# A change to a kernel

A Trainium2 kernel in raw Bass. Each change is traced through the code before it is run; then its result is given, and at the end why.

## The inputs

From the reference program:

~~~python
D_MODEL = 1024
BATCH = 1
SEQ = 256
DEPTH = 2
N_MIXERS = 2
N_CONV = (DEPTH + 1) // 2
N_NSA = DEPTH // 2
CONV_WIDTH = 31
HEAD_DIM = 64
N_HEADS = D_MODEL // HEAD_DIM
N_KV = 4
GROUP = N_HEADS // N_KV
CMP_BLOCK = 32
CMP_STRIDE = 16
CMP_HIDDEN = 256
SLC_BLOCK = 64
N_SEL = 16
WINDOW = 512
Q_BLOCK = 32
ROPE_THETA = 10000.0
NSA_IN = N_HEADS * HEAD_DIM + 6 * N_KV * HEAD_DIM + 3 * N_HEADS
N_GROUPS = 4
EXPERTS_PER_GROUP = 8
N_EXPERTS = N_GROUPS * EXPERTS_PER_GROUP
EXPERT_TOPK = 2
D_EXPERT = 512
EXPERT_BLOCK = 256
PLE_DIM = 256
EPS = 1e-6
NEG = -1e30
kernel_name = "hybrid_conv_nsa_hmoe_ple"
_drawn_inputs = setup_inputs
def setup_inputs(seed: int = 0) -> dict:
    key = jax.random.key(seed)
    ks = iter(jax.random.split(key, 40))
    D, F = D_MODEL, D_EXPERT
    def nrm(shape, fan_in):
        return jax.random.normal(next(ks), shape, jnp.float32) * (fan_in ** -0.5)
    def gain(shape):
        return 1.0 + 0.02 * jax.random.normal(next(ks), shape, jnp.float32)
    def small(shape, s=0.02):
        return s * jax.random.normal(next(ks), shape, jnp.float32)
    x = jax.random.normal(next(ks), (BATCH, SEQ, D), jnp.float32)
    p = jax.random.normal(next(ks), (DEPTH, BATCH, SEQ, PLE_DIM), jnp.float32)
    offset = jax.random.randint(next(ks), (BATCH, 1), 0, 1024, dtype=jnp.int32)
    positions = (offset + jnp.arange(SEQ, dtype=jnp.int32)[None, :]).astype(jnp.int32)
    return {
        "x": x, "p": p, "positions": positions,
        "g_mix": gain((DEPTH, D)), "g_ffn": gain((DEPTH, D)), "g_ple": gain((DEPTH, D)),
        "conv_w_pw1": nrm((N_CONV, D, 2 * D), D), "conv_b_pw1": small((N_CONV, 2 * D)),
        "conv_w_dw": nrm((N_CONV, CONV_WIDTH, D), CONV_WIDTH), "conv_b_dw": small((N_CONV, D)),
        "conv_ln_g": gain((N_CONV, D)), "conv_ln_b": small((N_CONV, D)),
        "conv_w_pw2": nrm((N_CONV, D, D), D), "conv_b_pw2": small((N_CONV, D)),
        "nsa_w_in": nrm((N_NSA, D, NSA_IN), D),
        "nsa_q_norm": gain((N_NSA, HEAD_DIM)), "nsa_k_norm": gain((N_NSA, 3, HEAD_DIM)),
        "nsa_cmp_pe": small((N_NSA, 2, CMP_BLOCK, HEAD_DIM), 0.1),
        "nsa_cmp_w1": nrm((N_NSA, 2, CMP_BLOCK * HEAD_DIM, CMP_HIDDEN), CMP_BLOCK * HEAD_DIM),
        "nsa_cmp_w2": nrm((N_NSA, 2, CMP_HIDDEN, HEAD_DIM), CMP_HIDDEN),
        "nsa_w_out": nrm((N_NSA, N_HEADS * HEAD_DIM, D), N_HEADS * HEAD_DIM),
        "moe_w_rg": nrm((DEPTH, D, N_GROUPS), D), "moe_b_rg": small((DEPTH, N_GROUPS), 0.01),
        "moe_w_re": nrm((DEPTH, D, N_EXPERTS), D), "moe_b_re": small((DEPTH, N_EXPERTS), 0.01),
        "moe_w_gate": nrm((DEPTH, N_EXPERTS, D, F), D), "moe_w_up": nrm((DEPTH, N_EXPERTS, D, F), D),
        "moe_w_down": nrm((DEPTH, N_EXPERTS, F, D), F),
        "ple_w_proj": nrm((DEPTH, PLE_DIM, D), PLE_DIM), "ple_w_gate": nrm((DEPTH, D, D), D),
    }
def setup_inputs(seed=0):
    import zlib
    import numpy as np
    out = dict(_drawn_inputs(seed))
    spreads = {}
    factors = {'g_ple': 8.0, 'nsa_q_norm': 8.0, 'nsa_k_norm': 8.0, 'moe_b_rg': 2.769, 'moe_b_re': 4.107}
    for name, (base, spread) in spreads.items():
        noise = np.random.default_rng([zlib.crc32(name.encode()), seed]).standard_normal(out[name].shape)
        drawn = base * np.exp(spread * noise) if base else spread * noise
        out[name] = __import__('jax').numpy.asarray(drawn.astype(out[name].dtype))
    for name, factor in factors.items():
        out[name] = (out[name] * factor).astype(out[name].dtype)
    return out
~~~

## The kernel

This version passes the check below. Parts that the changes do not touch are left out, as marked.

~~~python
from contextlib import ExitStack
import numpy as np
import concourse.bass as bass
from concourse import mybir
ALU = mybir.AluOpType
ACT = mybir.ActivationFunctionType
F32 = mybir.dt.float32
I32 = mybir.dt.int32
AX = mybir.AxisListType
P = 128
DEPTH = 2
D = 1024
T = 256
NT = T // P
KD = D // P
TAPS = 31
HEADS, DH, NKV = 16, 64, 4
CMP_STRIDE, CMP_BLOCK, CMP_HID = 16, 32, 256
NC_ = T // CMP_STRIDE - 1
# ... lines 20 to 23 left out
EPS = 1e-6
# ... lines 25 to 32 left out
SCALE = DH ** -0.5
# ... lines 34 to 39 left out
def build(nc, x, p, positions, g_mix, g_ffn, g_ple, conv_w_pw1, conv_b_pw1, conv_w_dw, conv_b_dw,
# ... lines 41 to 43 left out
    with ExitStack() as ctx:
        def sb(name, shape, dt=F32):
            return ctx.enter_context(nc.sbuf_tensor(name, shape, dt))
        def sem(name):
            return ctx.enter_context(nc.semaphore(name))
        PS = ctx.enter_context(nc.psum_tensor("PS", [P, 8, 512], F32))
# ... lines 50 to 54 left out
        ppw = sb("ppw", [P, 4096])
# ... lines 56 to 72 left out
        def carve(n):
            a = off[0]
            off[0] += n
            assert off[0] <= 4480, off[0]
            return A[:, a:a + n]
# ... lines 78 to 101 left out
        rt_mem, rt_off = A[:, xfree[0]:xfree[1]], [0]
        def rt(n):
            rt_off[0] += n
            assert rt_off[0] <= xfree[1] - xfree[0]
            return rt_mem[:, rt_off[0] - n:rt_off[0]]
        R = rt(72).rearrange("p (t e) -> p t e", t=2)
        dg = rt(8).rearrange("p (t e) -> p t e", t=2)
        eg = rt(8).rearrange("p (t e) -> p t e", t=2)
        cg = rt(8).rearrange("p (t e) -> p t e", t=2)
        og = rt(8).rearrange("p (t e) -> p t e", t=2)
        lm = rt(64).rearrange("p (t e) -> p t e", t=2)
        dd = rt(64).rearrange("p (t e) -> p t e", t=2)
        O1 = rt(64).rearrange("p (t e) -> p t e", t=2)
        O2 = rt(64).rearrange("p (t e) -> p t e", t=2)
        Cc = rt(64).rearrange("p (t e) -> p t e", t=2)
        cnt = rt(32)
        ext = rt(32)
        sm = rt(32).rearrange("p (n t) -> p n t", t=2)
        off[0] = 0
        sq = ppw[:, 0:1536]
        wgate3 = ppw[:, 1536:1920].rearrange("p (k c) -> p k c", k=KD)
        rot_tmp = ppw[:, 2048:3072]
        tcos = ppw[:, 3072:3840].rearrange("p (t f m e) -> p t f m e", t=2, f=2, m=3)
        gn = ppw[:, 3840:4096].rearrange("p (m e) -> p m e", m=4)
# ... lines 126 to 132 stand in the diff
        mx = carve(2 * 8).rearrange("p (b n) -> p b n", b=2)
        nmx = carve(2 * 8).rearrange("p (b n) -> p b n", b=2)
        sme = carve(2 * 8).rearrange("p (b n) -> p b n", b=2)
        fac = carve(2 * 8).rearrange("p (b n) -> p b n", b=2)
        cst = carve(32 * 3).rearrange("p (n m) -> p n m", n=3)
        mka = carve(2 * NC_).rearrange("p (t n) -> p t n", t=2)
# ... lines 139 to 145 stand in the diff
        h1T = carve(2 * 128).rearrange("p (c n) -> p c n", c=2)
        kcx = carve(64 * 4).rearrange("p (n e) -> p n e", n=4)
        tcc = carve(128 + 64 * 3)
        mcol = carve(8)
        off[0] = 0
        sgm = [carve(256) for _ in range(2)]
        mu = carve(256)
        var = carve(256)
        wdw = carve(8 * TAPS).rearrange("p (c w) -> p c w", c=8)
        accb = [carve(256) for _ in range(2)]
        prow = carve(384)
        dgb = carve(2 * PE_TAPS * P).rearrange("p (b i q) -> p b i q", b=2, i=PE_TAPS)
        pac = [ppw[:, 2304:2560], ppw[:, 2560:2816]]
        ptm = ppw[:, 2816:3072]
        bpw2 = carve(1024)[0:1, :]
        wdw_rows = ppw[0:TAPS, 3072:4096]
        posi = sb("posi", [P, 4], I32)
        pp = ppw[:, 0:2048].rearrange("p (t d) -> p t d", t=NT)
        wproj = ppw[:, 2048:4096].rearrange("p (c d) -> p c d", c=2)
        pin = ppw[:, 0:512].rearrange("p (t d) -> p t d", t=NT)
        pT2 = eqr
        def w_gu(s):
            return ring[:, s, 0:8192].rearrange("p (g k f) -> p g k f", g=2, k=8)
        def w_dn(s):
# ... lines 170 to 179 left out
        S = ring[:, 1, :]
# ... lines 181 to 188 left out
        Pc = S[:, 2048:3072].rearrange("p (t n e) -> p t n e", t=2, n=16)
# ... lines 190 to 192 left out
        qT = hn[:, :, :].rearrange("p t (k q) -> p (t k) q", q=T)
        kT = xnT[:, :, :].rearrange("p (s g) q -> p s g q", s=2)
        x_in, vec_in, misc_in, p_in = sem("x_in"), sem("vec_in"), sem("misc_in"), sem("p_in")
        pw1_in = [sem(f"pw1_in{i}") for i in range(4)]
        w2_in = [sem(f"w2_in{i}") for i in range(2)]
        ple_in = [sem(f"ple_in{i}") for i in range(2)]
        proj_in = sem("proj_in")
        att_in, gate_in, mask_ok, c_bld = sem("att_in"), sem("gate_in"), sem("mask_ok"), sem("c_bld")
        tap_mm, dg_ok, ptap_ok, root_in, root_ok = sem("tap_mm"), sem("dg_ok"), sem("ptap_ok"), sem("root_in"), sem("root_ok")
        x_bld = sem("x_bld")
        pe_step, pool_step = sem("pe_step"), sem("pool_step")
        in_in = [sem(f"in_in{i}") for i in range(5)]
        gu_in = [sem(f"gu_in{i}") for i in range(2)]
        dn_in = [sem(f"dn_in{i}") for i in range(2)]
        out_st = sem("out_st")
        c_pool, c_dve, c_act = sem("c_pool"), sem("c_dve"), sem("c_act")
        const_ok = sem("const_ok")
        vtr, vec_ok = sem("vtr"), sem("vec_ok")
        h_dve, h_act = sem("h_dve"), sem("h_act")
        ssq_ok, var_ok, rs_ok, hn_dve, hn_act, tr_ok = sem("ssq_ok"), sem("var_ok"), sem("rs_ok"), sem("hn_dve"), sem("hn_act"), sem("tr_ok")
        xt_dve, xt_act = sem("xt_dve"), sem("xt_act")
        pw1_mm, sig_ok, glu_ok, conv_ok, lnmm, ln_c, ln_sq, ln_r, silu_ok, out_mm = [
            sem(s) for s in ("pw1_mm", "sig_ok", "glu_ok", "conv_ok", "lnmm", "ln_c", "ln_sq",
                             "ln_r", "silu_ok", "out_mm")]
        ptr, pT_ok, pp_mm, pp_ok = sem("ptr"), sem("pT_ok"), sem("pp_mm"), sem("pp_ok")
        rt_mm, rt_d, rt_e, rt_c, rt_pf, rt_s, rt_row, row_dve, row_act, tab_ok = [
            sem(s) for s in ("rt_mm", "rt_d", "rt_e", "rt_c", "rt_pf", "rt_s", "rt_row", "row_dve",
                             "row_act", "tab_ok")]
        sel_ok, wT_ok, wT_free = sem("sel_ok"), sem("wT_ok"), sem("wT_free")
        ga_mm, xg_ok, xt_mm, xgT_ok = sem("ga_mm"), sem("xg_ok"), sem("xt_mm"), sem("xgT_ok")
        gu_mm, sil_ok, h_ok, ht_mm, hT_ok, y_mm, y_ok = [
            sem(s) for s in ("gu_mm", "sil_ok", "h_ok", "ht_mm", "hT_ok", "y_mm", "y_ok")]
        slot_free = sem("slot_free")
        XN = ("x_sel", "x_ga", "x_xg", "x_xt", "x_xgT", "x_gu", "x_sil", "x_h", "x_ht", "x_hT", "x_y", "x_ysb", "x_done", "x_wT")
        X = {n: sem(n) for n in XN}
        pl_mm, pl_sig, pl_mul = sem("pl_mm"), sem("pl_sig"), sem("pl_mul")
        xp_mm, xp_ok, xpt_mm, xpt_ok, B_ok = sem("xp_mm"), sem("xp_ok"), sem("xpt_mm"), sem("xpt_ok"), sem("B_ok")
        kv_mm, kv_dve, kv_act, gate_mm, gate_ok, q_mm = (sem("kv_mm"), sem("kv_dve"), sem("kv_act"), sem("gate_mm"),
                                                         sem("gate_ok"), sem("q_mm"))
        trig_ok, sin_ok = sem("trig_ok"), sem("sin_ok")
        sq_ok, sq_used, rot_ok = sem("sq_ok"), sem("sq_used"), sem("rot_ok")
        s_sclv = sem("s_sclv")
# ... lines 235 to 241 stand in the diff
            sem(s) for s in ("s_mm", "s_max", "s_exp", "s_fac", "s_scl", "t_mm", "pt_dve", "pt_act", "o_mm",
                             "o_ok")]
        block = ctx.enter_context(nc.Block())
        @block.sync
        def _(sp):
            def cols(w, n):
                return w.rearrange("(k p) n -> p k n", p=P)[:, :, 512 * n:512 * (n + 1)]
            def expert(L, e, s):
                for g, w in enumerate((moe_w_gate, moe_w_up)):
                    sp.dma_start(ring[:, s, 4096 * g:4096 * (g + 1)].rearrange("p (j r) -> p j r", j=4),
                                 w[L, e].rearrange("(j p c) f -> p j (c f)", j=4, c=2)).then_inc(gu_in[s], 16)
                sp.dma_start(ring[:, s, 8192:12288].rearrange("p (f r) -> p f r", f=2),
                             moe_w_down[L, e].rearrange("(f p c) d -> p f (c d)", f=2, c=2)).then_inc(dn_in[s], 16)
            def experts(L):
                with sp.Fori(1, NE // 2) as it:
                    for s in range(2):
                        sp.wait_ge(slot_free, it * 2 + (s - 1 + NE * L))
                        expert(L, it * 2 + s, s)
            def embeddings(L):
                sp.dma_start(pin, p[L, 0].rearrange("(t q) d -> q t d", q=P)).then_inc(p_in, 16)
                sp.dma_start(wproj, ple_w_proj[L].rearrange("(c p) d -> p c d", p=P)).then_inc(proj_in, 16)
            for t in range(NT):
                sp.dma_start(h[:, t, :], x[0, t * P:(t + 1) * P, :]).then_inc(x_in, 16)
            for r, v in ((ROW_MIX, g_mix), (ROW_FFN, g_ffn), (ROW_PLE, g_ple), (ROW_BPW1, conv_b_pw1),
# ... lines 266 to 294 left out
            for m, v in enumerate((nsa_q_norm[0:1, :], nsa_k_norm[0, 1:2, :], nsa_k_norm[0, 2:3, :], nsa_k_norm[0, 0:1, :])):
                sp.dma_start(gn[:, m, :], v.broadcast_to([P, DH])).then_inc(att_in, 16)
            sp.dma_start(invb, inv_freq.broadcast_to([P, DH // 2])).then_inc(att_in, 16)
# ... lines 298 to 327 left out
        def _(pe):
# ... lines 329 to 445 left out
            def moe(L):
# ... lines 447 to 502 left out
                with pe.Fori(0, NE // 2) as it:
                    for s in range(2):
# ... lines 505 to 525 left out
                        with pe.If(more > 0):
                            with pe.Fori(0, more) as r:
                                c = before + r + 1
                                pe.wait_ge(X["x_sel"], c)
                                pe.wait_ge(xgT_ok, gi)
                                gather(xsel).then_inc(X["x_ga"], 1)
                                pe.wait_ge(X["x_xg"], c)
                                xg_T().then_inc(X["x_xt"], 1)
                                pe.wait_ge(X["x_xgT"], c)
                                gate_up(s, xxgT).then_inc(X["x_gu"], 1)
                                pe.wait_ge(X["x_h"], c)
                                h_T().then_inc(X["x_ht"], 1)
                                pe.wait_ge(X["x_hT"], c)
                                down(s).then_inc(X["x_y"], 1)
                                pe.wait_ge(X["x_wT"], c)
                                pe.wait_ge(X["x_ysb"], c)
                                scatter(xwT).then_inc(X["x_done"], 1)
# ... lines 543 to 549 left out
            pe.sem_inc(X["x_done"], 1)
# ... lines 551 to 564 left out
            pe.wait_ge(gate_in, 16)
            for t in range(NT):
                for k in range(KD):
                    i = pe.matmul(PS[:, 6, 64 * t:64 * t + 48], xnT[:, k, t * P:(t + 1) * P], wgate3[:, k, :],
                                  start=(k == 0), stop=(k == KD - 1))
            i.then_inc(gate_mm, 1)
            pe.wait_ge(xp_ok, 2)
            for s in range(2):
                for g in range(NKV):
                    i = pe.transpose(PS[:, s, g * P:(g + 1) * P], xp[:, s, g, :, :].rearrange("p u e -> p (u e)"), ident[:, :])
                i.then_inc(xpt_mm, 1)
            for s in range(2):
                i = pe.transpose(PS[:, 7, 16 * s:16 * s + 16], pei[0:16, s, :], ident[0:16, 0:16])
            i.then_inc(xpt_mm, 1)
            pe.wait_ge(kv_dve, 4)
            pe.wait_ge(kv_act, 4)
            for t in range(NT):
                for n in range(2):
                    pe.wait_ge(in_in[n], 16)
                    tokens_out(dense(R0[2] if n == 0 else WB[0]), 2 + 2 * n + t, t, q_mm)
            for s in range(2):
                pe.wait_ge(w2_in[s], 32)
                pe.wait_ge(B_ok, s + 1)
                w1 = (WB[1] if s == 0 else WB[2]).rearrange("p (j n) -> p j n", j=16)
# ... lines 589 to 595 stand in the diff
                for c in range(2):
                    i = pe.transpose(PS[:, 0, 256 + 64 * c:256 + 64 * c + 60], h1v[s][0:60, c * P:(c + 1) * P], ident[0:60, 0:60])
                i.then_inc(c1_t, 1)
                pe.wait_ge(c1_T, s + 1)
                if s == 0:
                    for c in range(2):
                        i = pe.matmul(PS[0:60, 0, 0:64], h1T[:, c, 0:60], w2c[:, 0, c, :], start=(c == 0), stop=(c == 1))
                else:
                    for c in range(2):
                        for g in range(4):
                            for q in range(4):
# ... lines 607 to 625 stand in the diff
                        hp = 2 * b + kk
# ... lines 627 to 646 stand in the diff
                    pe.wait_ge(s_max, 9 * hp - 1)
                else:
                    pe.wait_ge(sc_d, 1)
                for t in range(NT):
                    for i_ in range(2):
                        r = slice(64 * i_, 64 * i_ + 64)
                        i = pe.matmul(PS[:, 2 * t + i_, 0:256 * (t + 1)], qT[r, hp, t * P:(t + 1) * P],
                                      kT[r, :, g, 0:P * (t + 1)], start=True, stop=True)
                i.then_inc(s_mm, 1)
            def probs_T(hp):
                pe.wait_ge(s_scl, 2 * (hp + 1))
                pe.wait_ge(s_sclv, hp + 1)
                if hp > 0:
                    pe.wait_ge(pt_dve, hp)
                    pe.wait_ge(pt_act, 2 * hp)
                for n in range(12):
                    i_, s, q = n // 6, (n // 3) % 2, n % 3
                    src = Pb[:, hp % 2, i_, 128 * s:128 * s + 128] if q == 0 else \
                        Pb[:, hp % 2, i_, 256 + 256 * s + 128 * (q - 1):256 + 256 * s + 128 * q]
                    i = pe.transpose(PS[:, 4 + n // 4, (n % 4) * P:(n % 4 + 1) * P], src, ident[:, :])
                    if n % 4 == 3:
                        i.then_inc(t_mm, 1)
            def pv(hp):
                g = hp // 2
# ... lines 671 to 681 left out
                for i_ in range(2):
                    hd = 2 * hp + i_
                    r = slice(32 * (hd % 4), 32 * (hd % 4) + NC_)
# ... lines 685 to 689 left out
            for t in range(NT):
                for c in range(4):
                    i = pe.transpose(PS[:, 4 + c // 2, (2 * (c % 2) + t) * P:(2 * (c % 2) + t + 1) * P], Pc[:, t, 4 * c:4 * c + 4, :], ident[:, :])
# ... lines 693 to 706 left out
        def _(pool):
            g = nc.gpsimd
            own = [0]
            def link(i):
                own[0] += 1
                i.then_inc(c_pool, 1)
                pool.wait_ge(c_pool, own[0])
# ... lines 714 to 728 left out
            def rsqrt(n, x):
                pool.wait_ge(var_ok, n)
                g.tensor_tensor(x, x, nhalf[0:x.shape[0], 0:1].broadcast_to(list(x.shape)), ALU.pow).then_inc(rs_ok, 1)
# ... lines 732 to 746 left out
            def moe(L):
# ... lines 748 to 754 left out
                with pool.Fori(0, NE // 2) as it:
                    for s in range(2):
# ... lines 757 to 767 left out
                        with pool.If(more > 0):
# ... lines 769 to 771 left out
                            with pool.Fori(0, more) as r:
                                c = before + r
                                pool.wait_ge(X["x_done"], c + 1)
# ... lines 775 to 779 left out
                                build_block(xcur32, xcurc, xsel, xwT, x_bld, c * 5 + 2, X["x_sel"], X["x_wT"])
# ... lines 781 to 803 left out
            link(g.memset(mka, 0.0))
            link(g.memset(mk1, 1.0))
            for t in range(NT):
                for m, f in ((mka, NEG), (mk1, 0.0)):
                    link(g.affine_select(out=m[:, t, :], in_=m[:, t, :], compare_op=ALU.is_ge, fill=f,
                                         base=t * P - (CMP_BLOCK - 1), pattern=[[-CMP_STRIDE, NC_]], channel_multiplier=1))
            g.memset(mcol[:, 2:3], 0.0).then_inc(mask_ok, 1)
            rsqrt(5, mcol[0:60, 1:2])
# ... lines 812 to 820 left out
        def _(act):
            own = [0]
            def link(i):
                own[0] += 1
                i.then_inc(c_act, 1)
                act.wait_ge(c_act, own[0])
            def norm(a, row):
# ... lines 828 to 835 left out
                act.wait_ge(rs_ok, (1, 2, 3, 4, 6, 7)[a])
# ... lines 837 to 853 left out
            for g in range(NKV):
                fill2(posi[NC_ * g:NC_ * (g + 1), 2:3],
# ... lines 856 to 878 left out
            def moe(L):
# ... lines 880 to 882 left out
                nc.scalar.copy(pT2, PS[:, 5, :].rearrange("p (c q) -> p c q", c=2)).then_inc(pT_ok, 1)
                act.wait_ge(rt_d, 2 * L + 1)
                nc.scalar.activation(eg, dg, ACT.Exp).then_inc(rt_e, 1)
                for n in range(2):
                    for t in range(NT):
                        act.wait_ge(pp_mm, 4 * L + 2 * n + t + 1)
                        nc.scalar.copy(pp[:, t, 512 * n:512 * (n + 1)], PS[:, 2 * n + t, :]).then_inc(pp_ok, 1)
# ... lines 890 to 892 left out
                nc.scalar.copy(wrow, PS[:, 7, :].rearrange("p (a q) -> p a q", a=2)).then_inc(row_act, 1)
                g0 = (NE + 1) * L
                act.wait_ge(ga_mm, g0 + 1)
                nc.scalar.copy(xg, PS[:, BGX, 0:Q4]).then_inc(xg_ok, 1)
                act.wait_ge(tab_ok, L + 1)
                with act.Fori(0, NE // 2) as it:
                    for s in range(2):
# ... lines 900 to 904 left out
                        nc.scalar.copy(xg, PS[:, BGX, 0:Q4]).then_inc(xg_ok, 1)
                        act.wait_ge(y_mm, n)
                        nc.scalar.copy(ysb, PS[:, BY, 0:Q4]).then_inc(y_ok, 1)
# ... lines 908 to 910 left out
                        with act.If(more > 0):
                            with act.Fori(0, more) as r:
                                c = before + r + 1
                                act.wait_ge(X["x_ga"], c)
                                nc.scalar.copy(xg, PS[:, BGX, 0:Q4]).then_inc(X["x_xg"], 1)
                                act.wait_ge(X["x_gu"], c)
                                nc.scalar.activation(gs[64:128, :], PS[0:64, BGU, 0:256], ACT.Silu).then_inc(X["x_sil"], 1)
                                act.wait_ge(X["x_y"], c)
                                nc.scalar.copy(ysb, PS[:, BY, 0:Q4]).then_inc(X["x_ysb"], 1)
                act.wait_ge(slot_free, NE * (L + 1))
                for j in (1, 3):
                    nc.scalar.copy(h[:, :, Q4 * j:Q4 * (j + 1)],
# ... lines 923 to 934 left out
            moe(0)
            norm(3, ROW_MIX + 8)
            for u in range(2):
                act.wait_ge(xp_mm, u + 1)
                nc.scalar.copy(xp[:, :, :, u, :], PS[:, u, :].rearrange("p (s g e) -> p s g e", s=2, g=4)).then_inc(xp_ok, 1)
            for s in range(2):
                for t in range(NT):
                    act.wait_ge(kv_dve, 2 * s + t + 1)
                    nc.scalar.copy(vv[:, t, s, :], PS[:, 2 + 2 * s + t, 256:512]).then_inc(kv_act, 1)
            act.wait_ge(gate_mm, 1)
            nc.scalar.activation(gt, PS[:, 6, 0:128].rearrange("p (t c) -> p t c", t=2)[:, :, 0:48], ACT.Sigmoid).then_inc(gate_ok, 1)
            def squares_and_root(i, t, lo, n):
                if i:
                    act.wait_ge(sq_used, i)
                nc.scalar.activation(sq[:, 0:64 * n].rearrange("p (m e) -> p m e", m=n), raw[:, t, lo:lo + n, :], ACT.Square).then_inc(sq_ok, 1)
                act.wait_ge(root_in, i + 2)
                nc.scalar.activation(ssn[:, 24:24 + n], ssn[:, 24:24 + n], ACT.Sqrt).then_inc(root_ok, 1)
            for t in range(NT):
                squares_and_root(t, t, 16, 8)
            for t in range(NT):
                for n in range(2):
                    act.wait_ge(q_mm, 2 * t + n + 1)
                    nc.scalar.copy(raw[:, t, 8 * n:8 * n + 8, :],
                                   PS[:, 2 + 2 * n + t, :].rearrange("p (m e) -> p m e", m=8)).then_inc(c_act, 1)
# ... lines 959 to 981 stand in the diff
                act.wait_ge(s_max, 8 * (hp + 1) + (hp + 1))
                if hp >= 2:
                    act.wait_ge(s_fac, hp - 1)
                for i_ in range(2):
                    for t in range(NT):
                        for s in range(2):
                            n = 4 * i_ + 2 * t + s
                            v = Pb[:, hp % 2, i_, 256 * t + 128 * (t + 1) * s:256 * t + 128 * (t + 1) * (s + 1)]
                            nc.scalar.activation(v, v, ACT.Exp, scale=SCALE, bias=nmx[:, hp % 2, n:n + 1],
                                                 accum_out=sme[:, hp % 2, n:n + 1]).then_inc(s_exp, 1)
            exps(0)
            for c in range(1):
# ... lines 994 to 1006 stand in the diff
        @block.vector
        def _(dve):
            v = nc.vector
            own = [0]
            def link(i):
                own[0] += 1
                i.then_inc(c_dve, 1)
                dve.wait_ge(c_dve, own[0])
            def bc(ap, dims):
                return ap.broadcast_to(dims)
            def norm(a, row):
                if a > 0 and H_ACT[a]:
                    dve.wait_ge(h_act, H_ACT[a])
                if a > 0:
                    dve.wait_ge(h_dve, H_DVE[a])
                link(v.tensor_tensor_reduce(xnT[:, :, :].rearrange("p k q -> p (k q)")[:, 0:D], h[:, 0, :], h[:, 0, :], 1.0, 0.0,
                                            ALU.mult, ALU.add, rstd[:, 0, 0:1]))
                dve.wait_ge(ssq_ok, a + 1)
                v.tensor_scalar(rstd[:, 1, :], rstd[:, 0, :], 1.0 / D, EPS, ALU.mult, ALU.add).then_inc(var_ok, 1)
                dve.wait_ge(rs_ok, (1, 2, 3, 4, 6, 7)[a])
                v.tensor_scalar(hn[:, 0, :], h[:, 0, :], rstd[:, 1, 0:1], None, ALU.mult).then_inc(hn_dve, 1)
                if a == 0:
                    first_columns()
# ... lines 1030 to 1078 left out
            v.tensor_scalar(var, PS[:, 7, 0:T], 1.0 / D, EPS, ALU.mult, ALU.add).then_inc(root_in, 1)
# ... lines 1080 to 1089 left out
            def first_of(vals, mx_, onehot, idx, n, d):
                link(v.tensor_reduce(mx_, vals, AX.X, ALU.max))
                link(v.tensor_tensor(d, vals, bc(mx_.unsqueeze(2), [P, 2, n]), ALU.subtract))
                link(v.tensor_scalar(onehot, d, 0.0, -BIGI, ALU.is_equal, ALU.mult))
                link(v.tensor_tensor(onehot, onehot, bc(iot[:, 0:n].unsqueeze(1), [P, 2, n]), ALU.add))
                link(v.tensor_reduce(idx, onehot, AX.X, ALU.min))
                link(v.tensor_tensor(onehot, onehot, bc(idx.unsqueeze(2), [P, 2, n]), ALU.is_equal))
            def xgT_copy(dst, L):
                gain = g8[:, :, 4 * L:4 * L + 4].rearrange("p c j -> p j c").unsqueeze(3)
                return v.tensor_tensor(dst.rearrange("p (j c) s -> p j c s", c=2),
                                       PS[:, BGX, Q4:Q4 + 256].rearrange("p (c j s) -> p j c s", c=2, j=4),
                                       bc(gain, [P, 4, 2, SLOTS]), ALU.mult)
# ... lines 1102 to 1105 left out
            def moe(L):
# ... lines 1107 to 1111 left out
                link(v.tensor_reduce(sm[:, 0, :], lg, AX.X, ALU.max))
                v.tensor_tensor(dg, lg, bc(sm[:, 0, :].unsqueeze(2), [P, 2, NG]), ALU.subtract).then_inc(rt_d, 1)
                dve.wait_ge(rt_d, 2 * L + 1)
                link(v.tensor_scalar(og, dg, 0.0, -BIGI, ALU.is_equal, ALU.mult))
                link(v.tensor_tensor(og, og, bc(iot[:, 0:NG].unsqueeze(1), [P, 2, NG]), ALU.add))
                link(v.tensor_reduce(sm[:, 1, :], og, AX.X, ALU.min))
                link(v.tensor_tensor(og, og, bc(sm[:, 1, :].unsqueeze(2), [P, 2, NG]), ALU.is_equal))
                link(v.tensor_scalar(cg, og, -1.0, -NEG, ALU.add, ALU.mult))
                for t in range(NT):
                    grp = [P, NG, NEG_E]
                    link(v.tensor_tensor(lm[:, t, :].rearrange("p (g e) -> p g e", g=NG), le[:, t, :].rearrange("p (g e) -> p g e", g=NG),
                                         bc(og[:, t, :].unsqueeze(2), grp), ALU.mult))
                    link(v.tensor_tensor(lm[:, t, :].rearrange("p (g e) -> p g e", g=NG), lm[:, t, :].rearrange("p (g e) -> p g e", g=NG),
                                         bc(cg[:, t, :].unsqueeze(2), grp), ALU.add))
# ... lines 1126 to 1131 left out
                link(v.tensor_reduce(sm[:, 8, :], eg, AX.X, ALU.add))
# ... lines 1133 to 1139 left out
                for s, (O, ix) in enumerate(((O1, 5), (O2, 7))):
                    link(v.tensor_tensor(dd, pf, O, ALU.mult))
                    link(v.tensor_reduce(sm[:, 10, :], dd, AX.X, ALU.add))
# ... lines 1143 to 1168 left out
                with dve.Fori(0, NE // 2) as it:
                    for s in range(2):
# ... lines 1171 to 1181 left out
                        with dve.If(more > 0):
                            with dve.Fori(0, more) as r:
                                c = before + r + 1
                                dve.wait_ge(X["x_xt"], c)
                                xgT_copy(xxgT, L).then_inc(X["x_xgT"], 1)
                                dve.wait_ge(X["x_sil"], c)
                                hmul().then_inc(X["x_h"], 1)
                                dve.wait_ge(X["x_ht"], c)
                                hT_copy().then_inc(X["x_hT"], 1)
# ... lines 1191 to 1214 left out
            def trig_args():
# ... lines 1216 to 1220 left out
                for rows, dst, k, pos in ((P, trig[:, 0], trk[:, 0], posf[:, 0:1]), (P, trig[:, 1], trk[:, 1], posf[:, 1:2]),
                                          (60, tc2, kc2, posf[0:60, 2:3])):
                    v.tensor_scalar(dst, bc(invb[0:rows, :].unsqueeze(1), [rows, 2, DH // 2]), pos, None, ALU.mult).then_inc(c_dve, 1)
# ... lines 1224 to 1233 left out
            def gain_tables(dst, tr, gains, n):
                def g(lo):
                    x = gains[:, lo:lo + 32]
                    return bc(x.unsqueeze(1), [P, n, 32]) if n else x
# ... lines 1238 to 1251 left out
            ktab = tcc[0:60, 64:192].rearrange("p (f e) -> p f e", f=2)
# ... lines 1253 to 1259 left out
            for s in range(2):
                v.tensor_copy(xpT[:, s, :, :], PS[:, s, :].rearrange("p (g m) -> p g m", g=4)).then_inc(xpt_ok, 1)
                dve.wait_ge(xpt_ok, s + 1)
                for b in range(2):
                    x3 = xpT[:, s, :, 8 * b:8 * b + 8 * NC_].rearrange("p g (n j) -> p j g n", j=8)
                    i = v.tensor_tensor(Bc[:, s, 8 * b:8 * b + 8, :, :], x3,
                                        bc(peT[:, s, 8 * b:8 * b + 8].unsqueeze(2).unsqueeze(3), [P, 8, NKV, NC_]), ALU.add)
                i.then_inc(B_ok, 1)
            for i_, (t, lo, n) in enumerate(((0, 16, 8), (1, 16, 8), (0, 0, 16), (1, 0, 16))):
                dve.wait_ge(sq_ok, i_ + 1)
                v.tensor_reduce(ssn[:, 0:n], sq[:, 0:64 * n].rearrange("p (m e) -> p m e", m=n), AX.X, ALU.add).then_inc(sq_used, 1)
                dve.wait_ge(sq_used, i_ + 1)
                v.tensor_scalar(ssn[:, 24:24 + n], ssn[:, 0:n], 1.0 / DH, EPS, ALU.mult, ALU.add).then_inc(root_in, 1)
                dve.wait_ge(root_ok, i_ + 2)
                link(v.reciprocal(ssn[:, 24:24 + n], ssn[:, 24:24 + n]))
                x_ = raw[:, t, lo:lo + n, :]
                link(v.tensor_tensor(x_, x_, bc(ssn[:, 24:24 + n].unsqueeze(2), [P, n, 64]), ALU.mult))
                for m, lo2, nn in (((0, 0, 16),) if lo == 0 else ((1, 16, 4), (2, 20, 4))):
                    x_ = raw[:, t, lo2:lo2 + nn, :]
                    tA = bc(tcos[:, t, 0, m, :].unsqueeze(1), [P, nn, 64])
                    dst = rotq[:, t, :, :] if m == 0 else rotk[:, t, 4 * (m - 1):4 * m, 0, :]
                    tmp = rot_tmp[:, 0:64 * nn].rearrange("p (m e) -> p m e", m=nn)
                    v.tensor_tensor(dst, x_, tA, ALU.mult).then_inc(c_dve, 1)
                    for f in range(2):
                        i = v.tensor_tensor(tmp[:, :, 32 * f:32 * f + 32], x_[:, :, 32 * (1 - f):32 * (1 - f) + 32],
                                            bc(tcos[:, t, 1, m, 32 * f:32 * f + 32].unsqueeze(1), [P, nn, 32]), ALU.mult)
                        i.then_inc(c_dve, 1)
                    own[0] += 3
                    dve.wait_ge(c_dve, own[0])
                    if m > 0:
                        link(v.tensor_tensor(rotk[:, t, 4 * (m - 1):4 * m, 1, :], dst, tmp, ALU.add))
                    link(v.tensor_tensor(dst, dst, tmp, ALU.add))
                if lo == 0:
                    v.memset(mcol[:, 3 + t:4 + t], 0.0).then_inc(rot_ok, 1)
# ... lines 1294 to 1299 stand in the diff
                link(v.tensor_tensor(t1, xx, xx, ALU.mult))
                link(v.tensor_scalar(t1, t1, 0.044715, 1.0, ALU.mult, ALU.add))
# ... lines 1302 to 1340 stand in the diff
            link(v.tensor_reduce(cst[:, 0, :], pc3, AX.X, ALU.max))
            v.tensor_tensor(pc3, pc3, bc(cst[:, 0, :].unsqueeze(2), [P, 32, NC_]), ALU.subtract).then_inc(sc_d, 1)
            def maxes(hp):
                dve.wait_ge(s_mm, hp + 1)
                if hp >= 2:
                    dve.wait_ge(t_mm, 3 * (hp - 1))
                for i_ in range(2):
                    for t in range(NT):
                        for s in range(2):
                            n = 4 * i_ + 2 * t + s
                            w = 128 * (t + 1)
                            mk = cmask[:, 1, :] if t == 0 else cmask[:, :, :].rearrange("p a b -> p (a b)")
                            v.tensor_tensor_reduce(Pb[:, hp % 2, i_, 256 * t + w * s:256 * t + w * (s + 1)],
                                                   PS[:, 2 * t + i_, w * s:w * (s + 1)], mk, 1.0, NEG, ALU.add, ALU.max,
                                                   mx[:, hp % 2, n:n + 1]).then_inc(s_max, 1)
                dve.wait_ge(s_max, 9 * hp + 8)
                v.tensor_scalar(nmx[:, hp % 2, :], mx[:, hp % 2, :], -SCALE, None, ALU.mult).then_inc(s_max, 1)
            def factors(hp):
                dve.wait_ge(s_exp, 8 * (hp + 1))
                if hp == 0:
                    dve.wait_ge(gate_ok, 1)
                link(v.reciprocal(sme[:, hp % 2, :], sme[:, hp % 2, :]))
                for i_ in range(2):
                    hd = 2 * hp + i_
# ... lines 1365 to 1378 left out
            link(v.tensor_reduce(cst[:, 1, :], pc3, AX.X, ALU.add))
            link(v.reciprocal(cst[:, 2, :], cst[:, 1, :]))
            dve.wait_ge(gate_ok, 1)
            link(v.tensor_tensor(cst[:, 2, :].rearrange("p (t n) -> p t n", t=2), cst[:, 2, :].rearrange("p (t n) -> p t n", t=2),
                                 gt.rearrange("p t (n b) -> p t n b", b=3)[:, :, :, 0], ALU.mult))
            link(v.tensor_tensor(pc3, pc3, bc(cst[:, 2, :].unsqueeze(2), [P, 32, NC_]), ALU.mult))
            v.tensor_tensor(Pc[:, :, :, 0:NC_], Pc[:, :, :, 0:NC_], bc(mk1.unsqueeze(2), [P, 2, 16, NC_]), ALU.mult).then_inc(sc_p, 1)
# ... lines 1386 to 1407 left out
def kernel(**inputs):
# ... lines 1409 to 1415 left out
    half = DH // 2
# ... lines 1417 to 1423 left out
~~~

## The check

Each version is built for the chip and then run in the instruction-level simulator with its race detector on. The run must end, and the outputs must be finite and agree with the reference within bounds. A version can fail by a data race, a semaphore race, a deadlock, NaN or inf, wrong values, a read of memory that it has not written, or a refusal by the build. The simulator fills memory that was never written with NaN and refuses most reads of bytes that still belong to an earlier tile.

## Change 1, to the kernel above

~~~diff
--- before.py
+++ after.py
@@ -126,7 +126,7 @@
         invb = carve(DH // 2)
         trig = carve(128).rearrange("p (t f e) -> p t f e", t=2, f=2)
         trk = carve(128).rearrange("p (t f e) -> p t f e", t=2, f=2)
-        trg = carve(128).rearrange("p (t f e) -> p t f e", t=2, f=2)
+        kcB = carve(128).rearrange("p (g u n) -> p g u n", g=NKV, u=2)
         posf = carve(4)
         gt = carve(96).rearrange("p (t c) -> p t c", t=2)
         ssn = carve(48)
@@ -139,7 +139,6 @@
         mk1 = carve(2 * NC_).rearrange("p (t n) -> p t n", t=2)
         pei = carve(256).rearrange("p (s c) -> p s c", s=2)
         peT = carve(32).rearrange("p (s j) -> p s j", s=2)
-        kcT = carve(60)
         h1v = [sq[:, 768:1024], sq[:, 1024:1280]]
         vcr = carve(256).rearrange("p (g e) -> p g e", g=4)
         w2c = carve(256).rearrange("p (s c e) -> p s c e", s=2, c=2)
@@ -235,7 +234,7 @@
         c1_mm, c1_x, c1_s, c1_g, c1_t, c1_T, kc_mm, kc_x, kct_mm, kcT_ok, vcr_ok = [
             sem(s) for s in ("c1_mm", "c1_x", "c1_s", "c1_g", "c1_t", "c1_T", "kc_mm", "kc_x", "kct_mm",
                              "kcT_ok", "vcr_ok")]
-        qt_mm, qt_dve, qt_act = sem("qt_mm"), sem("qt_dve"), sem("qt_act")
+        qt_mm, qt_act = sem("qt_mm"), sem("qt_act")
         sc_mm, sc_d, sc_e, sc_p, sct_mm, pct_ok = (sem("sc_mm"), sem("sc_d"), sem("sc_e"), sem("sc_p"),
                                                    sem("sct_mm"), sem("pct_ok"))
         s_mm, s_max, s_exp, s_fac, s_scl, t_mm, pt_dve, pt_act, o_mm, o_ok = [
@@ -589,7 +588,7 @@
                 for j in range(16):
                     i = pe.matmul(PS[0:60, s, 0:256], Bc[:, s, j, :, :].rearrange("p g n -> p (g n)"), w1[:, j, :], start=(j == 0), stop=(j == 15))
                 i.then_inc(c1_mm, 1)
-            for s in range(2):
+            def mlp_out(s):
                 pe.wait_ge(c1_g, s + 1)
                 if s == 1:
                     pe.wait_ge(kc_x, 1)
@@ -607,19 +606,17 @@
                                 i = pe.matmul(PS[32 * q:32 * q + NC_, 1, 256 + 64 * g:256 + 64 * g + 64], h1T[:, c, NC_ * g:NC_ * (g + 1)],
                                               w2c[:, 1, c, :], start=(c == 0 and g == 0), stop=(c == 1), skip_group_check=True)
                 i.then_inc(kc_mm, 1)
-            for b in range(4):
-                if b == 0:
-                    pe.wait_ge(rot_ok, 1)
-                    pe.wait_ge(gate_ok, 1)
-                if b == 2:
-                    pe.wait_ge(qt_dve, 1)
-                    pe.wait_ge(qt_act, 1)
+            def k_T(b):
                 for kk in range(2):
                     for t in range(NT):
                         m = 4 * (b // 2) + 2 * (b % 2) + kk
                         i = pe.transpose(PS[:, 6 + b % 2, (2 * kk + t) * P:(2 * kk + t + 1) * P], rotk[:, t, m, :, :], ident[:, :])
                 i.then_inc(qt_mm, 1)
+            mlp_out(0)
             pe.wait_ge(rot_ok, 3)
+            pe.wait_ge(gate_ok, 1)
+            k_T(0)
+            k_T(1)
             for b in range(4):
                 for kk in range(2):
                     for t in range(NT):
@@ -627,20 +624,20 @@
                         i = pe.transpose(PS[:, 2 + b, (2 * kk + t) * P:(2 * kk + t + 1) * P],
                                          rotq[:, t, 2 * hp:2 * hp + 2, :], ident[:, :])
                 i.then_inc(qt_mm, 1)
+            pe.wait_ge(qt_act, 2)
+            k_T(2)
+            k_T(3)
+            mlp_out(1)
             pe.wait_ge(kc_x, 2)
             pe.transpose(PS[:, 0, 384:444], kcx[0:60, 2:4, :], ident[0:60, 0:60]).then_inc(kct_mm, 1)
-            pe.wait_ge(kcT_ok, 1)
+            pe.wait_ge(kcT_ok, 2)
+            pe.wait_ge(qt_act, 8)
+            for hp in range(8):
+                for t in range(NT):
+                    i = pe.matmul(PS[:, 0, 256 * t + 32 * hp:256 * t + 32 * hp + 32], qT[:, hp, t * P:(t + 1) * P],
+                                  kcB[:, hp // 2, :, :].rearrange("p u n -> p (u n)"), start=True, stop=True)
+            i.then_inc(sc_mm, 1)
             pe.wait_ge(vcr_ok, 1)
-            pe.wait_ge(qt_dve, 4)
-            pe.wait_ge(qt_act, 4)
-            for hp in range(8):
-                for t in range(NT):
-                    for i_ in range(2):
-                        r = slice(64 * i_, 64 * i_ + 64)
-                        o = 128 * t + 16 * hp
-                        i = pe.matmul(PS[:, i_, o:o + NC_], qT[r, hp, t * P:(t + 1) * P], kcT[r, NC_ * (hp // 2):NC_ * (hp // 2 + 1)],
-                                      start=True, stop=True)
-            i.then_inc(sc_mm, 1)
             def scores(hp):
                 g = hp // 2
                 if hp > 0:
@@ -959,23 +956,32 @@
                     own[0] += 1
                 act.wait_ge(c_act, own[0])
                 squares_and_root(2 + t, t, 0, 16)
-            for s in range(2):
+            def gelu_sigmoid(s):
                 act.wait_ge(c1_x, s + 1)
                 nc.scalar.activation(sq[0:60, 512:768], sq[0:60, 256:512], ACT.Sigmoid, scale=2.0 * float(np.sqrt(2.0 / np.pi))).then_inc(c1_s, 1)
+            def h1T_copy(s):
                 act.wait_ge(c1_t, s + 1)
                 nc.scalar.copy(h1T[:, :, 0:60], PS[:, 0, 256:384].rearrange("p (c n) -> p c n", c=2)[:, :, 0:60]).then_inc(c1_T, 1)
+            def kT_copy(b, n):
+                act.wait_ge(qt_mm, n)
+                nc.scalar.copy(kT[:, b // 2, 2 * (b % 2):2 * (b % 2) + 2, :],
+                               PS[:, 6 + b % 2, :].rearrange("p (k q) -> p k q", k=2)).then_inc(qt_act, 1)
+            gelu_sigmoid(0)
+            h1T_copy(0)
+            gelu_sigmoid(1)
+            kT_copy(0, 1)
+            kT_copy(1, 2)
+            for b in range(4):
+                act.wait_ge(qt_mm, 3 + b)
+                nc.scalar.copy(qT[:, 2 * b:2 * b + 2, :], PS[:, 2 + b, :].rearrange("p (k q) -> p k q", k=2)).then_inc(qt_act, 1)
+            kT_copy(2, 7)
+            kT_copy(3, 8)
+            h1T_copy(1)
             act.wait_ge(kc_mm, 2)
             act.wait_ge(const_ok, 1)
             for q in range(4):
                 i = nc.scalar.copy(vcr[32 * q:32 * q + NC_, :, :], PS[32 * q:32 * q + NC_, 1, 256:512].rearrange("p (g e) -> p g e", g=4))
             i.then_inc(vcr_ok, 1)
-            for b in (1, 3):
-                act.wait_ge(qt_mm, b + 1)
-                nc.scalar.copy(kT[:, b // 2, 2 * (b % 2):2 * (b % 2) + 2, :],
-                               PS[:, 7, :].rearrange("p (k q) -> p k q", k=2)).then_inc(qt_act, 1)
-            for b in (1, 3):
-                act.wait_ge(qt_mm, 4 + b + 1)
-                nc.scalar.copy(qT[:, 2 * b:2 * b + 2, :], PS[:, 2 + b, :].rearrange("p (k q) -> p k q", k=2)).then_inc(qt_act, 1)
             act.wait_ge(sc_d, 2)
             nc.scalar.activation(Pc[:, :, :, 0:NC_], Pc[:, :, :, 0:NC_], ACT.Exp, scale=SCALE).then_inc(sc_e, 1)
             def exps(hp):
@@ -994,13 +1000,13 @@
                 act.wait_ge(sct_mm, 1)
                 nc.scalar.copy(PcT[:, 0:2, :], PS[:, 4, :].rearrange("p (k q) -> p k q", k=2)).then_inc(pct_ok, 1)
             for hp in range(8):
-                if hp < 7:
-                    exps(hp + 1)
                 if hp >= 2:
                     act.wait_ge(o_mm, hp - 1)
                 for b in (1, 2):
                     act.wait_ge(t_mm, 3 * hp + b + 1)
                     nc.scalar.copy(pT[:, hp % 2, 512 * b:512 * (b + 1)], PS[:, 4 + b, :]).then_inc(pt_act, 1)
+                if hp < 7:
+                    exps(hp + 1)
                 act.wait_ge(o_mm, hp + 1)
                 nc.scalar.copy(OT[:, hp, :], PS[:, 7, 0:256]).then_inc(o_ok, 1)
             moe(1)
@@ -1294,6 +1300,8 @@
                 elif t == 1:
                     v.memset(mcol[:, 5:6], 0.0).then_inc(rot_ok, 1)
             for s in range(2):
+                if s == 1:
+                    dve.wait_ge(c1_g, 1)
                 dve.wait_ge(c1_mm, s + 1)
                 xx, t1, sg = sq[0:60, 0:256], sq[0:60, 256:512], sq[0:60, 512:768]
                 link(v.tensor_copy(xx, PS[0:60, s, 0:256]))
@@ -1302,39 +1310,32 @@
                 v.tensor_tensor(t1, t1, xx, ALU.mult).then_inc(c1_x, 1)
                 dve.wait_ge(c1_s, s + 1)
                 v.tensor_tensor(h1v[s][0:60, :], xx, sg, ALU.mult).then_inc(c1_g, 1)
-                if s == 0:
-                    dve.wait_ge(kc_mm, 1)
-                    link(v.tensor_copy(kcx[0:60, 0, :], PS[0:60, 0, 0:64]))
-                    v.tensor_copy(kcx[0:60, 1, :], kcx[0:60, 0, :]).then_inc(kc_x, 1)
-                    dve.wait_ge(kc_x, 1)
-                    link(v.tensor_tensor(kcx[0:60, 1, :], kcx[0:60, 0, :], kcx[0:60, 0, :], ALU.mult))
-                    link(v.tensor_reduce(mcol[0:60, 0:1], kcx[0:60, 1, :], AX.X, ALU.add))
-                    v.tensor_scalar(mcol[0:60, 1:2], mcol[0:60, 0:1], 1.0 / DH, EPS, ALU.mult, ALU.add).then_inc(var_ok, 1)
-                    dve.wait_ge(rs_ok, 5)
-                    link(v.tensor_scalar(kcx[0:60, 0, :], kcx[0:60, 0, :], mcol[0:60, 1:2], None, ALU.mult))
-                    link(v.tensor_tensor(kcx[0:60, 2, :], kcx[0:60, 0, :], ktab[:, 0, :], ALU.mult))
-                    for f in range(2):
-                        link(v.tensor_tensor(kcx[0:60, 1, 32 * f:32 * f + 32], kcx[0:60, 0, 32 * (1 - f):32 * (1 - f) + 32],
-                                             ktab[:, 1, 32 * f:32 * f + 32], ALU.mult))
-                    link(v.tensor_tensor(kcx[0:60, 3, :], kcx[0:60, 2, :], kcx[0:60, 1, :], ALU.add))
-                    v.tensor_tensor(kcx[0:60, 2, :], kcx[0:60, 2, :], kcx[0:60, 1, :], ALU.add).then_inc(kc_x, 1)
-                    dve.wait_ge(kc_x, 2)
-            for b in (0, 2):
-                dve.wait_ge(qt_mm, b + 1)
-                v.tensor_copy(kT[:, b // 2, 2 * (b % 2):2 * (b % 2) + 2, :],
-                              PS[:, 6, :].rearrange("p (k q) -> p k q", k=2)).then_inc(qt_dve, 1)
-            for b in (0, 2):
-                dve.wait_ge(qt_mm, 4 + b + 1)
-                v.tensor_copy(qT[:, 2 * b:2 * b + 2, :], PS[:, 2 + b, :].rearrange("p (k q) -> p k q", k=2)).then_inc(qt_dve, 1)
+            dve.wait_ge(kc_mm, 1)
+            link(v.tensor_copy(kcx[0:60, 0, :], PS[0:60, 0, 0:64]))
+            v.tensor_copy(kcx[0:60, 1, :], kcx[0:60, 0, :]).then_inc(kc_x, 1)
+            dve.wait_ge(kc_x, 1)
+            link(v.tensor_tensor(kcx[0:60, 1, :], kcx[0:60, 0, :], kcx[0:60, 0, :], ALU.mult))
+            link(v.tensor_reduce(mcol[0:60, 0:1], kcx[0:60, 1, :], AX.X, ALU.add))
+            v.tensor_scalar(mcol[0:60, 1:2], mcol[0:60, 0:1], 1.0 / DH, EPS, ALU.mult, ALU.add).then_inc(var_ok, 1)
+            dve.wait_ge(rs_ok, 5)
+            link(v.tensor_scalar(kcx[0:60, 0, :], kcx[0:60, 0, :], mcol[0:60, 1:2], None, ALU.mult))
+            link(v.tensor_tensor(kcx[0:60, 2, :], kcx[0:60, 0, :], ktab[:, 0, :], ALU.mult))
+            for f in range(2):
+                link(v.tensor_tensor(kcx[0:60, 1, 32 * f:32 * f + 32], kcx[0:60, 0, 32 * (1 - f):32 * (1 - f) + 32],
+                                     ktab[:, 1, 32 * f:32 * f + 32], ALU.mult))
+            link(v.tensor_tensor(kcx[0:60, 3, :], kcx[0:60, 2, :], kcx[0:60, 1, :], ALU.add))
+            v.tensor_tensor(kcx[0:60, 2, :], kcx[0:60, 2, :], kcx[0:60, 1, :], ALU.add).then_inc(kc_x, 1)
+            dve.wait_ge(kc_x, 2)
+            link(v.memset(kcB, 0.0))
             dve.wait_ge(kct_mm, 1)
-            v.tensor_copy(kcT, PS[:, 0, 384:444]).then_inc(kcT_ok, 1)
+            for u in range(2):
+                r = slice(64 * u, 64 * u + 64)
+                v.tensor_copy(kcB[r, :, u, 0:NC_], PS[r, 0, 384:444].rearrange("p (g n) -> p g n", g=NKV)).then_inc(kcT_ok, 1)
+            link(v.memset(Pc[:, :, :, NC_:], 0.0))
+            dve.wait_ge(mask_ok, 1)
             dve.wait_ge(sc_mm, 1)
-            dve.wait_ge(mask_ok, 1)
-            link(v.memset(Pc[:, :, :, NC_:], 0.0))
-            for i_ in range(2):
-                for t in range(NT):
-                    i = v.tensor_tensor(Pc[:, t, i_::2, 0:NC_], PS[:, i_, 128 * t:128 * (t + 1)].rearrange("p (m n) -> p m n", m=8)[:, :, 0:NC_],
-                                        bc(mka[:, t, :].unsqueeze(1), [P, 8, NC_]), ALU.add)
+            i = v.tensor_tensor(Pc[:, :, :, 0:NC_], PS[:, 0, :].rearrange("p (t m n) -> p t m n", t=NT, m=HEADS)[:, :, :, 0:NC_],
+                                bc(mka.unsqueeze(2), [P, NT, HEADS, NC_]), ALU.add)
             i.then_inc(sc_d, 1)
             dve.wait_ge(sc_d, 1)
             pc3 = Pc.rearrange("p t n e -> p (t n) e")[:, :, 0:NC_]
~~~

### Trace

1. Inventory.
   - Carves: `trg` (128) becomes `kcB` [g=4,u=2,n=16], also 128. `kcT` (60) goes, so every later carve of that list sits 60 words lower. Semaphore `qt_dve` goes.
   - PE: the MLP loop becomes `mlp_out(s)`, and K transposes become `k_T(b)`, on banks 6/7. Order is now `mlp_out(0)`, K 0–1, Q 0–3, K 2–3, `mlp_out(1)`, key transpose. Compressed scores are 16 matmuls of 32 columns into bank 0.
   - ACT: takes all kT/qT copies, with new positions. `exps(hp+1)` moves after the pT copies.
   - DVE: new wait on `c1_g`. The kc chain moves after both MLP halves, `kcB` is filled by a memset and two copies, and one add replaces four.

2. Space and names. `kcB` equals `trg` in size and 60 words are released, so the list shrinks. No printed line outside the diff uses `trg`, `kcT` or `qt_dve`. Omitted lines cannot be inspected for them, nor for when DMAs fill the shifted `w2c`.

3. Does the DVE now overwrite `sq` scratch too early at s=1? The s=0 pass reads `xx` and `sg` in the `h1v[0]` multiply, which increments `c1_g`. At s=1 `dve.wait_ge(c1_g, 1)` stands before `link(v.tensor_copy(xx, ...))`. `t1` was read by sigmoid(0), finished at `c1_s` 1. Sigmoid(1) writes `sg` only after `c1_x` 2, which follows that wait. `h1v[0]` is columns 768–1023 and `h1v[1]` 1024–1279, so PE reading the first does not meet the second write. The added wait does the work the kc block formerly did.

4. Bank 0 and bank 1 in the MLP. `mlp_out(0)` waits `c1_g` 1, so the DVE has read bank 0 columns 0–255. PE writes transposes at 256–383, ACT reads them after `c1_t` 1, and PE waits `c1_T` 1 before writing 0–63. Meanwhile the DVE at s=1 reads bank 1, a different bank. The DVE copies 0–63 after `kc_mm` 1 and then increments `kc_x`. `mlp_out(1)` waits `c1_g` 2 and `kc_x` 1 before touching bank 0 again or writing bank 1. `h1T` is overwritten by ACT after `c1_t` 2; the earlier matmuls that read it are older on PE, and the Trainium skill on the tensor engine states that matmuls complete in program order.

5. Transpose counts. `qt_mm`: K0=1, K1=2, Q=3,4,5,6, K2=7, K3=8. ACT waits 1, 2, then `3 + b` = 3..6, then 7, 8. `qt_act` reaches 2 after K0 and K1, and PE waits for 2 before reusing banks 6 and 7. It reaches 8 after K3, and PE waits 8 before scores. Increments all come from ACT in one FIFO. `gate_ok` protects bank 6 from the sigmoid read, and `rot_ok` 3 covers rotk and both rotq halves, since the K rotations are earlier in the DVE loop.

6. Can this order lock? DVE finishes the rotation loop, then s=0 (needs `c1_mm` 1 and sigmoid(0)). ACT goes to `h1T_copy(0)`, which needs PE's `mlp_out(0)`, which needs `c1_g` 1. DVE at s=1 needs only `c1_mm` 2 and sigmoid(1), which ACT issues after `h1T_copy(0)`. PE proceeds through K0, K1 and Q without ACT, stops at `qt_act` 2, and ACT passes sigmoid(1) and supplies it. K2 and K3 are copied, then `h1T_copy(1)` meets `mlp_out(1)`, which needs `kc_x` 1; DVE supplies that after s=1. The key chain needs Pool's `rs_ok` 5 from `var_ok`, unchanged in count. PE's `kc_x` 2 comes from the DVE alone. Nothing circles.

7. kcB: is every byte written before the matmul? `link(v.memset(kcB, 0.0))` completes before the copies. u=0 copies partitions 0–63, u=1 partitions 64–127; each covers n=0..14 for four groups and increments `kcT_ok`. PE waits 2. Column 15 and the off-diagonal halves remain zero. PE cannot write bank 0 over 384–443 while the DVE reads, by the same wait.

8. Values and shapes. For hp, lhsT is qT of both heads on 128 partitions, and rhs is [128,32]. Output column u*16+n sums only rows of half u, so it equals the old K=64 product for head 2hp+u. Column offset 256t+32hp+16u+n is (t, m=2hp+u, n) in the [2,16,16] view. Last trip: t=1, hp=7 ends at 256+224+32=512, one full bank. Each column set gets exactly one `start=True` matmul, so clearing the bank's written-bits loses no partial sum. The heads previously went to `Pc[:, t, i_::2]`, the same mapping. The query group is `hp // 2`, as before.

9. The add: out [128,2,16,15], PSUM input of the same shape, `mka.unsqueeze(2)` broadcast to it; one PSUM tensor input is allowed on VectorE. The later `mk1` multiply has the same four-dimensional form. `mask_ok` and `sc_mm` precede it. One `sc_d` increment matches the following wait.

10. The Pc tail memset now precedes `sc_mm`. Pc lies in ring slot 1, whose other views are partly omitted. It runs after `kct_mm`, though, hence after PE's rot transposes; PE's `c1_T` 2 also places ACT's qT/kT copies before it. The still-running score matmuls read `qT` (hn) and `kcB` (A), not the ring.

11. Leaving the compressed stage: `vcr_ok` is now waited after score issue, but the scores write bank 0 while ACT reads bank 1. It still precedes `scores(0)`, which waits `sc_d` 1. Banks 2–5 were read by ACT before `qt_act` 8.

12. Main loop on ACT: at hp=0 it copies on `t_mm` 2, 3, then `exps(1)`. `probs_T(0)` needs scaling from `exps(0)`, already issued. At hp=3 the copies need `probs_T(3)`, whose exponentials `exps(3)` came at the end of hp=2, and `o_mm` 2. At hp=7 no exps remain. `maxes(hp+1)` requires `t_mm` 3*hp, met earlier. A cycle would need the DVE to require `s_exp` of hp+1 before scaling hp; `factors(hp)` waits only 8(hp+1). The PE and DVE loop bodies are left out, so their interleaving stays unseen.

13. Weighing: no printed line gives a race, lost wait or wrong index. The riskiest access is the block-diagonal `kcB` read together with the bank 0 overwrite, closed by `pe.wait_ge(kcT_ok, 2)`. Remaining doubt lies in the omitted loop bodies and hidden uses of removed names. The forecast is a pass.

Verdict before the run: it passes the check (chance of passing: 86 in 100).

### Result

The version passed the check.

## Why change 1 passed

A near version failed with a data race:

~~~text
RaceCondition: Single-core race (core 0)
WRITE(ppw) without proper synchronization with prior op READ(ppw) which is DVE instruction #524, but this WRITE is only synchronized with DVE instructions through #523.
Prior Instruction I-4916 : DVE TensorTensor wait:S[c1_s]>=1 out=[dt.float32@ppw_set+768:[[4096, 60], [1, 256]]] in=[dt.float32@ppw_set:[[4096, 60], [1, 256]], dt.float32@ppw_set+512:[[4096, 60], [1, 256]]] op=AluOpType.mult  update:S[c1_g]++1
Current Instruction I-4918 : DVE TensorCopy wait:S[c1_mm]>=2 out=[dt.float32@ppw_set:[[4096, 60], [1, 256]]] in=[dt.float32@PS_set+512:[[4096, 60], [1, 256]]]  update:S[c_dve]++1
~~~

From that version to this one:

~~~diff
--- before.py
+++ after.py
@@ -1301,4 +1301,6 @@
                     v.memset(mcol[:, 5:6], 0.0).then_inc(rot_ok, 1)
             for s in range(2):
+                if s == 1:
+                    dve.wait_ge(c1_g, 1)
                 dve.wait_ge(c1_mm, s + 1)
                 xx, t1, sg = sq[0:60, 0:256], sq[0:60, 256:512], sq[0:60, 512:768]
~~~

The edit most easily breaks in the DVE loop over `s`. The removed `if s == 0:` block held `dve.wait_ge(kc_mm, 1)`; PE's `mlp_out(0)` reaches that increment only after `c1_g` 1, so the old s=1 pass began with the s=0 multiply complete. With the block moved below the loop, nothing else on the DVE covers it: `c1_mm` 2 comes from PE matmuls that depend on `Bc` and the weights, not on the multiply.

The line that keeps it right is `dve.wait_ge(c1_g, 1)` under `if s == 1:`. The near version differs by exactly those two lines. Its message names the pair: I-4916, the TensorTensor that reads `ppw` at 0 and 512 (`xx`, `sg`) and increments `c1_g`, and I-4918, the TensorCopy waiting `c1_mm`>=2 that writes `ppw` at 0 (`xx`). The writer was synchronized with DVE instructions only through #523, and the read is #524.

The rule comes from the message: issue order on the DVE does not order one compute instruction's write after an earlier one's read. The vector-engine page shows a same-engine hazard only for read-after-write; whether this write-after-read would harm a chip is not run.

The other new access, `kcB`, is held by `pe.wait_ge(kcT_ok, 2)`: two copies, one increment each.

The trace in hindsight. The forecast was right. Step 3 decided it: it asked whether the DVE overwrites `sq` scratch early at s=1, found `c1_g` 1, and noted that the removed kc block formerly did that work; the near run confirms it. The recounts hold: `qt_mm` 1 to 8, `qt_act` 2 and 8, `kcT_ok` 2, end of the score columns 256+224+32=512.

True but beside the point, step 10: "PE's `c1_T` 2 also places ACT's qT/kT copies before it". PE waits `c1_T` 2 before the second kc matmuls; the DVE memset reaches it through `kct_mm`, so the ordering stands but those copies write `hn` and `xnT`, and say nothing about Pc's ring bytes.

Steps 2, 10 and 12 left hidden lines open; the pass settles them for the simulator only.

To carry over. When a block with a cross-engine wait is moved out of a loop that reuses scratch, check whether that wait also ordered the next trip's overwrite after the same engine's last read, and whether a new wait replaces it.
